# Program-order hints on weight splits limited to the attention phase, and a separate home for the first layer norm's scale and shift rows

A Trainium2 kernel in Tile, reviewed for correctness before it was run.

## The reference

~~~python
import math
import jax, jax.numpy as jnp
from jax import lax
import numpy as np
D_MODEL = 1024
BATCH = 1
SEQ = 512
DEPTH = 1
SB_HEADS = 16
SB_HEAD_DIM = 64
SB_WIDTH = SB_HEADS * SB_HEAD_DIM
CONV_CHANNELS = D_MODEL
CONV_WIDTH = 31
D_FF = 2816
Q_BLOCK = 128
N_SUBLAYERS = 3
N_MOD = 3
MACARON_WEIGHT = 0.5
DEEPNORM_ALPHA = (2.0 * DEPTH) ** 0.25
DEEPNORM_BETA = (8.0 * DEPTH) ** -0.25
LN_EPS = 1e-5
IN_SPLITS = (SB_WIDTH, SB_WIDTH, SB_WIDTH, CONV_CHANNELS, CONV_CHANNELS, D_MODEL, D_MODEL)
IN_WIDTH = sum(IN_SPLITS)
kernel_name = "hybrid_stickbreak_conformer_macaron_deepnorm_adaln"
def layer_norm(x, g, b):
    xf = x.astype(jnp.float32)
    mu = jnp.mean(xf, axis=-1, keepdims=True)
    var = jnp.mean(jnp.square(xf - mu), axis=-1, keepdims=True)
    y = (xf - mu) * lax.rsqrt(var + LN_EPS) * g.astype(jnp.float32) + b.astype(jnp.float32)
    return y.astype(x.dtype)
def swiglu(u, w_gu, w_down):
    a, g = jnp.split(u @ w_gu, 2, axis=-1)
    return (jax.nn.silu(a) * g) @ w_down
def stick_breaking_attention(q, k, v):
    seq = q.shape[2]
    scale = 1.0 / math.sqrt(q.shape[-1])
    outs = []
    for blk in range(seq // Q_BLOCK):
        start = blk * Q_BLOCK
        end = start + Q_BLOCK
        qb = q[:, :, start:end]
        kb = k[:, :, :end]
        vb = v[:, :, :end]
        z = jnp.einsum('bhqd,bhkd->bhqk', qb, kb).astype(jnp.float32) * scale
        t_idx = start + jnp.arange(Q_BLOCK)[:, None]
        s_idx = jnp.arange(end)[None, :]
        mask = s_idx < t_idx
        log_keep = jnp.where(mask, jax.nn.log_sigmoid(-z), 0.0)
        between = lax.cumsum(log_keep, axis=3, reverse=True) - log_keep
        log_w = jax.nn.log_sigmoid(z) + between
        w = jnp.where(mask, jnp.exp(log_w), 0.0)
        outs.append(jnp.einsum('bhqk,bhkd->bhqd', w.astype(vb.dtype), vb))
    return jnp.concatenate(outs, axis=2)
def conformer_conv(a, b, w_dw, b_dw, g, beta):
    h = a * jax.nn.sigmoid(b)
    h = lax.conv_general_dilated(
        h, w_dw[:, None, :].astype(h.dtype), window_strides=(1,),
        padding=[(CONV_WIDTH - 1, 0)], dimension_numbers=('NWC', 'WIO', 'NWC'),
        feature_group_count=CONV_CHANNELS) + b_dw
    return jax.nn.silu(layer_norm(h, g, beta))
def setup_inputs(seed: int = 0) -> dict:
    key = jax.random.key(seed)
    ks = jax.random.split(key, 32)
    L, D, C = DEPTH, D_MODEL, CONV_CHANNELS
    def nrm(k, shape, std):
        return jax.random.normal(k, shape, jnp.float32) * std
    x = nrm(ks[0], (BATCH, SEQ, D), 1.0)
    c = nrm(ks[1], (BATCH, D), 1.0)
    w_ada = nrm(ks[2], (L, D, N_SUBLAYERS * N_MOD * D), 0.5 * D ** -0.5)
    b_ada = nrm(ks[3], (L, N_SUBLAYERS * N_MOD * D), 0.02)
    ffn1_w_gu = nrm(ks[4], (L, D, 2 * D_FF), D ** -0.5)
    ffn1_w_down = nrm(ks[5], (L, D_FF, D), D_FF ** -0.5 * DEEPNORM_BETA)
    ln1_g = 1.0 + nrm(ks[6], (L, D), 0.02)
    ln1_b = nrm(ks[7], (L, D), 0.02)
    w_qk = nrm(ks[8], (L, D, 2 * SB_WIDTH), D ** -0.5)
    w_v = nrm(ks[9], (L, D, SB_WIDTH), D ** -0.5 * DEEPNORM_BETA)
    w_rest = nrm(ks[10], (L, D, 2 * C + 2 * D), D ** -0.5)
    w_in = jnp.concatenate([w_qk, w_v, w_rest], axis=-1)
    w_sb_out = nrm(ks[11], (L, SB_WIDTH, D), SB_WIDTH ** -0.5 * DEEPNORM_BETA)
    conv_w = nrm(ks[12], (L, CONV_WIDTH, C), CONV_WIDTH ** -0.5)
    conv_b = nrm(ks[13], (L, C), 0.02)
    conv_ln_g = 1.0 + nrm(ks[14], (L, C), 0.02)
    conv_ln_b = nrm(ks[15], (L, C), 0.02)
    w_conv_out = nrm(ks[16], (L, C, D), C ** -0.5 * DEEPNORM_BETA)
    w_out = nrm(ks[17], (L, D, D), D ** -0.5 * DEEPNORM_BETA)
    ln2_g = 1.0 + nrm(ks[18], (L, D), 0.02)
    ln2_b = nrm(ks[19], (L, D), 0.02)
    ffn2_w_gu = nrm(ks[20], (L, D, 2 * D_FF), D ** -0.5)
    ffn2_w_down = nrm(ks[21], (L, D_FF, D), D_FF ** -0.5 * DEEPNORM_BETA)
    ln3_g = 1.0 + nrm(ks[22], (L, D), 0.02)
    ln3_b = nrm(ks[23], (L, D), 0.02)
    return {"x": x, "c": c, "w_ada": w_ada, "b_ada": b_ada,
            "ffn1_w_gu": ffn1_w_gu, "ffn1_w_down": ffn1_w_down, "ln1_g": ln1_g, "ln1_b": ln1_b,
            "w_in": w_in, "w_sb_out": w_sb_out, "conv_w": conv_w, "conv_b": conv_b,
            "conv_ln_g": conv_ln_g, "conv_ln_b": conv_ln_b, "w_conv_out": w_conv_out,
            "w_out": w_out, "ln2_g": ln2_g, "ln2_b": ln2_b,
            "ffn2_w_gu": ffn2_w_gu, "ffn2_w_down": ffn2_w_down, "ln3_g": ln3_g, "ln3_b": ln3_b}
def reference(x, c, w_ada, b_ada, ffn1_w_gu, ffn1_w_down, ln1_g, ln1_b, w_in, w_sb_out,
              conv_w, conv_b, conv_ln_g, conv_ln_b, w_conv_out, w_out, ln2_g, ln2_b,
              ffn2_w_gu, ffn2_w_down, ln3_g, ln3_b):
    bsz, seq, _ = x.shape
    split_idx = list(np.cumsum(IN_SPLITS)[:-1])
    for l in range(DEPTH):
        mod = (jax.nn.silu(c) @ w_ada[l] + b_ada[l]).reshape(bsz, N_SUBLAYERS * N_MOD, 1, D_MODEL)
        sh1, sc1, g1, sh2, sc2, g2, sh3, sc3, g3 = [mod[:, i] for i in range(N_SUBLAYERS * N_MOD)]
        u = x * (1.0 + sc1) + sh1
        x = layer_norm(DEEPNORM_ALPHA * x + g1 * (MACARON_WEIGHT * swiglu(u, ffn1_w_gu[l], ffn1_w_down[l])),
                       ln1_g[l], ln1_b[l])
        u = x * (1.0 + sc2) + sh2
        q, k, v, glu_a, glu_b, gate_a, gate_b = jnp.split(u @ w_in[l], split_idx, axis=-1)
        heads = lambda t: t.reshape(bsz, seq, SB_HEADS, SB_HEAD_DIM).transpose(0, 2, 1, 3)
        y_sb = stick_breaking_attention(heads(q), heads(k), heads(v))
        y_sb = y_sb.transpose(0, 2, 1, 3).reshape(bsz, seq, SB_WIDTH) @ w_sb_out[l]
        y_conv = conformer_conv(glu_a, glu_b, conv_w[l], conv_b[l], conv_ln_g[l], conv_ln_b[l]) @ w_conv_out[l]
        merged = jax.nn.sigmoid(gate_a) * y_sb + jax.nn.sigmoid(gate_b) * y_conv
        x = layer_norm(DEEPNORM_ALPHA * x + g2 * (merged @ w_out[l]), ln2_g[l], ln2_b[l])
        u = x * (1.0 + sc3) + sh3
        x = layer_norm(DEEPNORM_ALPHA * x + g3 * (MACARON_WEIGHT * swiglu(u, ffn2_w_gu[l], ffn2_w_down[l])),
                       ln3_g[l], ln3_b[l])
    return x
_first_inputs = setup_inputs
def setup_inputs(seed=0):
    import zlib
    import numpy as np
    out = dict(_first_inputs(seed))
    spreads = {}
    factors = {'b_ada': 8.0,
     'ln1_g': 7.331,
     'ln1_b': 7.658,
     'conv_b': 31.946,
     'conv_ln_g': 64.0,
     'conv_ln_b': 64.0,
     'ln2_g': 8.377,
     'ln2_b': 8.154,
     'ln3_g': 7.988,
     'ln3_b': 8.228}
    for name, (base, spread) in spreads.items():
        noise = np.random.default_rng([zlib.crc32(name.encode()), seed]).standard_normal(out[name].shape)
        drawn = base * np.exp(spread * noise) if base else spread * noise
        out[name] = __import__('jax').numpy.asarray(drawn.astype(out[name].dtype))
    for name, factor in factors.items():
        out[name] = (out[name] * factor).astype(out[name].dtype)
    return out
_drawn_inputs = setup_inputs
def setup_inputs(seed=0):
    import zlib
    import numpy as np
    out = dict(_drawn_inputs(seed))
    spreads = {}
    factors = {'conv_ln_g': 16.776,
     'conv_ln_b': 16.498,
     'ln3_g': 7.613,
     'ln3_b': 7.911,
     'w_sb_out': 3.355}
    for name, (base, spread) in spreads.items():
        noise = np.random.default_rng([zlib.crc32(name.encode()), seed]).standard_normal(out[name].shape)
        drawn = base * np.exp(spread * noise) if base else spread * noise
        out[name] = __import__('jax').numpy.asarray(drawn.astype(out[name].dtype))
    for name, factor in factors.items():
        out[name] = (out[name] * factor).astype(out[name].dtype)
    return out
~~~

## The kernel before

This version passed the check below.

~~~python
from contextlib import ExitStack
import concourse.bass as bass
import concourse.tile as tile
from concourse import mybir
from concourse._compat import with_exitstack
F32 = mybir.dt.float32
F32R = mybir.dt.float32r
BF16 = mybir.dt.bfloat16
AF = mybir.ActivationFunctionType
ALU = mybir.AluOpType
PSUM = bass.MemoryType.PSUM
P = 128
S = 512
D = 1024
KC = D // P
NT = S // P
FF = 2816
NF = FF // P
NH = 16
DH = 64
CW = 31
NFIRST = 8
SEG = 2
RES = 4
LATE_AT = (0, 1)
FIRST_DVE = (1, 3)
PIECES = ((0, 512), (512, 1024))
LAG = 2
ADA = 3
TH = 3
AHEAD = 3
CONV_PACE = 2.4
NH_BUF = 4
ALPHA = 2.0 ** 0.25
EPS = 1e-5
QSCALE = 0.125
@with_exitstack
def decoder_block(ctx: ExitStack, tc: tile.TileContext, a: dict, out: bass.AP):
    nc = tc.nc
    core = ctx.enter_context(tc.tile_pool(name="core", bufs=1))
    wts = ctx.enter_context(tc.tile_pool(name="wts", bufs=1))
    banks = {}
    def open_pool(name, side="left", space=None):
        kw = {"space": space} if space is not None else {"side": side}
        cm = tc.tile_pool(name=name, bufs=1, reuse_waits="tile", **kw)
        return cm, cm.__enter__()
    def close_pool(cm):
        cm.__exit__(None, None, None)
    def open_banks(name, **bufs):
        if banks:
            close_pool(banks["cm"])
        banks["cm"], banks["pool"] = open_pool(name, space=PSUM)
        banks["bufs"] = bufs
    def bank(name, tag="ps"):
        return banks["pool"].tile([P, 512], F32, tag=tag, name=name, bufs=banks["bufs"][tag])
    open_banks("psum1", ps=8)
    cvec = core.tile([P, KC], F32, name="cvec")
    vec = core.tile([P, 13 * KC], F32, name="vec")
    sc = core.tile([P, KC], F32, name="silu_c")
    ones = core.tile([P, P], F32, tag="uf", name="ones", bufs=2)
    nc.gpsimd.memset(ones, 1.0)
    ident = core.tile([P, P], F32, name="ident")
    nc.gpsimd.affine_select(ident, ones, [[-1, P]], ALU.is_equal, 0.0, base=0, channel_multiplier=1)
    ones_r = core.tile([P, P], F32R, name="ones_r")
    nc.vector.tensor_copy(ones_r, ones)
    own_token = core.tile([P, S], BF16, name="own_token")
    nc.gpsimd.memset(own_token[:, 0 : S - P], 0.0)
    nc.gpsimd.affine_select(own_token[:, S - P : S], ones, [[1, P]], ALU.is_equal, 0.0, base=0, channel_multiplier=-1)
    mhalf = core.tile([P, 1], F32, name="mhalf")
    nc.gpsimd.memset(mhalf, -0.5)
    b0pair = vec[:, 0:16].rearrange("p (c two) -> p c two", two=2)
    ln_gT = {1: vec[:, 16:24], 2: vec[:, 32:40]}
    ln_bT = {1: vec[:, 24:32], 2: vec[:, 40:48]}
    cv_b = vec[:, 48:56]
    cln_g = vec[:, 56:64]
    cln_b = vec[:, 64:72]
    ada_bT = vec[:, 72:104]
    cv_w = core.tile([P, KC, CW], F32, name="cv_w")
    issued = {}
    def load(dst, src, chain=False):
        ins = nc.sync.dma_start(dst, src).ins
        if "last" in issued:
            tc.add_manual_dep(ins, issued["last"].name,
                              mybir.DependencyInfo(mybir.DependencyClass.NoSync, mybir.DependencyReason.DATA),
                              reason="first loads in order of use")
        if chain:
            issued["last"] = ins
    def split_w(raw, lo_eng):
        hi = wts.tile([P, 1024], F32R, align_bytes=256, tag="whi", name="whi", bufs=5)
        lo = wts.tile([P, 1024], F32R, align_bytes=256, tag="wlo", name="wlo", bufs=5)
        nc.scalar.copy(hi, raw)
        lo_eng.tensor_sub(lo, raw, hi.bitcast(F32))
        return hi, lo
    def raw_tile(src, chain=False):
        raw = wts.tile([P, 1024], F32, tag="raw", name="raw", bufs=3)
        load(raw, src, chain)
        return raw
    def load_w(src, lo_eng=None):
        return split_w(raw_tile(src), lo_eng or nc.gpsimd)
    def load_added(src):
        raw = raw_tile(src)
        hi = wts.tile([P, 1024], F32R, align_bytes=256, tag="whi", name="whi", bufs=5)
        lo = wts.tile([P, 1024], F32R, align_bytes=256, tag="wlo", name="wlo", bufs=5)
        tc.keep_in_program_order(nc.scalar.copy(hi, raw))
        tc.keep_in_program_order(nc.scalar.mul(lo, hi.bitcast(F32), -1.0))
        nc.gpsimd.dma_start(out=lo, in_=src, accum_op=ALU.add)
        return hi, lo
    def load_gated(src, G):
        raw = raw_tile(src)
        nc.gpsimd.tensor_mul(raw, raw, G)
        return split_w(raw, nc.vector)
    def dense(ps, w, u, c0=0, c1=S, k0=0, k1=KC):
        (wh, wl), (uh, ul) = w, u
        for k in range(k0, k1):
            ks = slice(k * P, (k + 1) * P)
            nc.tensor.matmul(ps[:, c0:c1], wh[:, ks], mov(uh, k)[:, c0:c1], start=(k == 0), stop=False)
            nc.tensor.matmul(ps[:, c0:c1], wh[:, ks], mov(ul, k)[:, c0:c1], start=False, stop=False)
            nc.tensor.matmul(ps[:, c0:c1], wl[:, ks], mov(uh, k)[:, c0:c1], start=False, stop=(k == KC - 1))
    def mov(u, k):
        return u[k] if isinstance(u, list) else u[:, k, :]
    def new_u():
        uh = core.tile([P, KC, S], F32R, align_bytes=256, tag="uh", name="uh")
        ul = core.tile([P, KC, S], F32R, align_bytes=256, tag="ul", name="ul")
        return uh, ul
    background = []
    fetches = []
    def bg(n):
        for _ in range(min(n, len(background))):
            background.pop(0)()
    def prefetch(n):
        for _ in range(min(n, len(fetches))):
            fetches.pop(0)()
    def ada_ring(pool, n=ADA):
        def fetch(src):
            got = {}
            def issue():
                got["raw"] = pool.tile([P, D], F32, tag="ada", name="ada", bufs=n)
                load(got["raw"], src)
            fetches.append(issue)
            return got
        return fetch
    mods = {}
    def column_sums(parts, raw, crow):
        w = D // SEG
        for q in range(parts.shape[-1]):
            qs = slice(q * w, (q + 1) * w)
            nc.vector.scalar_tensor_tensor(raw[:, qs], raw[:, qs], 1.0, crow[:, qs], ALU.mult, ALU.mult,
                                           accum_out=parts[:, q : q + 1])
    def ada_columns(pool, ring, m, idx, crow):
        v = core.tile([P, KC], F32, name=f"mod_{m}")
        state = {}
        rows = [ring(a["ada_t"][idx, c]) for c in range(KC)]
        def step(c):
            if c == 0:
                state["parts"] = pool.tile([P, KC, SEG], F32, tag="parts", name="parts", bufs=2)
            column_sums(state["parts"][:, c, :], rows[c]["raw"], crow)
            if c == KC - 1:
                nc.vector.tensor_reduce(v, state["parts"], mybir.AxisListType.X, ALU.add)
                nc.vector.tensor_add(v, v, ada_bT[:, idx * KC : (idx + 1) * KC])
                mods[m] = v
        for c in range(KC):
            background.append(lambda c=c: step(c))
    def ada_row(pool, ring, home, m, idx, factor):
        g = home.tile([P, D], F32, name=f"mod_{m}")
        state = {}
        rows = [ring(a["ada_w"][idx, k]) for k in range(KC)]
        def step(k):
            raw = rows[k]["raw"]
            if k == 0:
                load(g, a["ada_b"][idx : idx + 1, :].broadcast_to([P, D]))
                state["acc"] = pool.tile([P, D], F32, tag="r", name="acc", bufs=2)
                nc.vector.tensor_scalar_mul(state["acc"], raw, sc[:, 0:1])
            else:
                acc = state["acc"]
                nc.vector.scalar_tensor_tensor(acc, raw, sc[:, k : k + 1], acc, ALU.mult, ALU.add)
        def end():
            acc = state["acc"]
            ah = pool.tile([P, D], F32R, tag="r", name="ah", bufs=2)
            nc.scalar.copy(ah, acc)
            for h in range(2):
                hs = slice(h * 512, (h + 1) * 512)
                al = core.tile([P, 512], F32R, tag="uf", name="al", bufs=2)
                nc.vector.tensor_sub(al, acc[:, hs], ah[:, hs].bitcast(F32))
                ps = bank(f"ps_{m}_{h}")
                nc.tensor.matmul(ps, ones_r, ah[:, hs], start=True, stop=False)
                nc.tensor.matmul(ps, ones_r, al, start=False, stop=True)
                nc.vector.tensor_add(g[:, hs], g[:, hs], ps)
            if factor != 1.0:
                nc.scalar.mul(g, g, factor)
            mods[m] = g
        for k in range(KC):
            background.append(lambda k=k: step(k))
        background.append(end)
        fetches.append(lambda: None)
    def affine_vectors(which, msc, msh):
        A = core.tile([P, KC], F32, name=f"A{which}")
        B = core.tile([P, KC], F32, name=f"B{which}")
        nc.vector.scalar_tensor_tensor(A, mods[msc], 1.0, ln_gT[which], ALU.add, ALU.mult)
        nc.vector.scalar_tensor_tensor(B, mods[msc], 1.0, ln_bT[which], ALU.add, ALU.mult)
        nc.vector.tensor_add(B, B, mods[msh])
        return A, B
    x_t = {}
    def residual_stats(pool, t, banks_t):
        r = pool.tile([P, D], F32, tag="r", name="r", bufs=2)
        st = pool.tile([P, 2, 6], F32, tag="st", name="st", bufs=2)
        for i, (c0, c1) in enumerate(PIECES):
            h, cs = c0 // 512, slice(c0, c1)
            nc.vector.tensor_add(r[:, cs], banks_t[h][:, c0 - h * 512 : c1 - h * 512], x_t[t][:, cs])
            nc.vector.bn_stats(st[:, i, :], r[:, cs])
        mv = pool.tile([P, 2], F32, tag="mv", name="mv", bufs=2)
        nc.vector.bn_aggr(mv, st)
        ve = pool.tile([P, 1], F32, tag="ve", name="ve", bufs=2)
        nc.vector.tensor_scalar_add(ve, mv[:, 1:2], EPS)
        rstd = pool.tile([P, 1], F32, tag="rstd", name="rstd", bufs=2)
        nc.gpsimd.tensor_tensor(rstd, ve, mhalf, ALU.pow)
        return r, mv, rstd
    def normalize(pool, t, banks_t):
        r, mv, rstd = residual_stats(pool, t, banks_t)
        n = core.tile([P, D], F32, tag=f"x{t}", name=f"n{t}")
        nc.vector.tensor_scalar(n, r, mv[:, 0:1], rstd, ALU.subtract, ALU.mult)
        x_t[t] = n
    def modulate(t, A, B, u):
        n = x_t[t]
        uh, ul = u
        ts_ = slice(t * P, (t + 1) * P)
        for h in range(2):
            ps = bank("ps_tr", "z" if t < NT - 1 else ("pw", "po")[h]) if "z" in banks["bufs"] else bank("ps_tr")
            for c in range(4):
                cc = 4 * h + c
                nc.tensor.transpose(ps[:, c * P : (c + 1) * P], n[:, cc * P : (cc + 1) * P], ident)
            uf = core.tile([P, 4, P], F32, tag="uf", name="uf", bufs=2)
            for c in range(4):
                cc = 4 * h + c
                nc.scalar.activation(uf[:, c, :], ps[:, c * P : (c + 1) * P], AF.Identity,
                                     bias=B[:, cc : cc + 1], scale=A[:, cc : cc + 1])
            dst = uh[:, 4 * h : 4 * h + 4, ts_]
            nc.scalar.copy(dst, uf)
            nc.vector.tensor_sub(ul[:, 4 * h : 4 * h + 4, ts_], uf, dst.bitcast(F32))
    late = []
    def layer_norm_to_u(pool, t, banks_t, A, B, u):
        normalize(pool, t, banks_t)
        late.append(lambda: modulate(t, A, B, u))
        if 1 <= t <= 2:
            late.pop(0)()
    def finish_x(which):
        row = {}
        def fetch(v):
            row[v] = raw_tile(a[f"ln{which}_{v}"].broadcast_to([P, D]))
            nc.scalar.mul(row[v], row[v], ALPHA)
        def apply(t, v):
            if t == 0:
                fetch(v)
            op = nc.gpsimd.tensor_mul if v == "g" else nc.gpsimd.tensor_add
            tc.keep_in_program_order(op(x_t[t], x_t[t], row[v]))
        return [lambda t=t, v=v: apply(t, v) for v in "gb" for t in range(NT)]
    def ln_rows(pool, which):
        rows = []
        for v in "gb":
            row = pool.tile([P, D], F32, tag="ln" + v, name="ln" + v)
            load(row, a[f"ln{which}_{v}"].broadcast_to([P, D]))
            rows.append(row)
        return rows
    def layer_norm_out(pool, t, banks_t, rows):
        r, mv, rstd = residual_stats(pool, t, banks_t)
        o = core.tile([P, D], F32, tag=f"x{t}", name="o")
        g, b = rows
        dve_from = {0: 512, 1: 512, 2: 512}.get(t, 0)
        if dve_from:
            cs = slice(D - dve_from, D)
            shift = pool.tile([P, 1], F32, tag="shift", name="shift", bufs=2)
            nc.vector.scalar_tensor_tensor(shift, mv[:, 0:1], -1.0, rstd, ALU.mult, ALU.mult)
            nc.scalar.activation(o[:, cs], r[:, cs], AF.Identity, bias=shift, scale=rstd)
            nc.gpsimd.tensor_mul(o[:, cs], o[:, cs], g[:, cs])
            nc.gpsimd.tensor_add(o[:, cs], o[:, cs], b[:, cs])
            nc.sync.dma_start(out[t * P : (t + 1) * P, cs], o[:, cs])
        for c0 in range(0, D - dve_from, 512):
            cs = slice(c0, c0 + 512)
            nc.vector.scalar_tensor_tensor(o[:, cs], r[:, cs], mv[:, 0:1], g[:, cs], ALU.subtract, ALU.mult)
            nc.vector.scalar_tensor_tensor(o[:, cs], o[:, cs], rstd, b[:, cs], ALU.mult, ALU.add)
            nc.sync.dma_start(out[t * P : (t + 1) * P, cs], o[:, cs])
    def down(nk, part, w_src, G, tok_done):
        acc = [[bank(f"y{t}{h}") for h in range(2)] for t in range(NT)]
        def products(k, t, w, s, pieces):
            (wh, wl), (sh, sl) = w, s
            tsl = slice(t * P, (t + 1) * P)
            for i, (st, wt) in enumerate(((sh, wh), (sh, wl), (sl, wh))):
                for c0, c1 in pieces:
                    h = c0 // 512
                    nc.tensor.matmul(acc[t][h][:, c0 - h * 512 : c1 - h * 512], st[:, tsl], wt[:, c0:c1],
                                     start=(k == 0 and i == 0 and c0 % 512 == 0),
                                     stop=(k == nk - 1 and i == 2 and c1 % 512 == 0))
        for k in range(nk - RES):
            n = 1 + (k % 4 == 0)
            prefetch(n)
            w = load_gated(w_src(k), G)
            s = part(k)
            for t in range(NT):
                products(k, t, w, s, PIECES)
            bg(n)
        last = [(k, load_gated(w_src(k), G), part(k)) for k in range(nk - RES, nk)]
        for t in range(NT):
            for piece in PIECES:
                for k, w, s in last:
                    products(k, t, w, s, (piece,))
            tok_done(t, acc[t])
    def dense_group(names, srcs, u, first, tags=None):
        ws = [load_w(s, nc.vector if first and i in FIRST_DVE else None) for i, s in enumerate(srcs)]
        pss = [bank(n, tag) for n, tag in zip(names, tags or ["ps"] * len(names))]
        if first:
            for c in range(2):
                for i, (ps, w) in enumerate(zip(pss, ws)):
                    dense(ps, w, u, c * 256, c * 256 + 256)
                    if c == 0 and i in LATE_AT and late:
                        late.pop(0)()
        else:
            for ps, w in zip(pss, ws):
                dense(ps, w, u)
        return pss
    def ffn(which, u, wgu, wdn, gate, first_done, tok_done):
        with tc.tile_pool(name=f"ffn{which}", bufs=1, reuse_waits="tile") as fp:
            sF = [None] * NF
            def gated(j, pa, pg):
                s = fp.tile([P, S], F32, tag="sF", name=f"sF{j}", bufs=NF)
                nc.scalar.activation(s, pa, AF.Silu)
                nc.vector.tensor_mul(s, s, pg)
                sF[j] = s
            j = first_done(gated, fp)
            while j < NF:
                first = which == 2 and j < 2
                n = 1 + j % 2 if which == 1 else 1
                prefetch(n)
                pairs = [j, j + 1] if first else [j]
                names = [f"h{i}{x}" for i in pairs for x in "ag"]
                srcs = [a[wgu][i, x] for i in pairs for x in range(2)]
                pss = dense_group(names, srcs, u, first)
                for q, i in enumerate(pairs):
                    gated(i, pss[2 * q], pss[2 * q + 1])
                j += len(pairs)
                bg(n)
                if which == 1 and j > NF - 2 * NT and j % 2:
                    load_x(j // 2 - (NF // 2 - NT))
            def part(f):
                sh = fp.tile([P, S], F32R, align_bytes=256, tag="sh", name="sh", bufs=RES + 1)
                sl = fp.tile([P, S], F32R, align_bytes=256, tag="sl", name="sl", bufs=RES + 1)
                nc.scalar.copy(sh, sF[f])
                nc.vector.tensor_sub(sl, sF[f], sh.bitcast(F32))
                return sh, sl
            down(NF, part, lambda f: a[wdn][f], mods[gate], tok_done)
    u1 = new_u()
    ln1_cm, lnp = open_pool("ln1")
    crow = lnp.tile([P, D], F32, name="crow")
    nc.sync.dma_start(crow, a["c"].broadcast_to([P, D]))
    nc.gpsimd.dma_start(vec[:, 0 : 2 * KC], a["vecs"][:, 0 : 2 * KC])
    nc.scalar.activation(crow, crow, AF.Silu)
    b1 = core.tile([P, KC, 2], F32, name="b1")
    def first_group(gated, fp):
        pss = [bank(f"first{i}") for i in range(NFIRST)]
        uh, ul = u1
        def in_turn(ins):
            tc.keep_in_program_order(ins)
        for k in range(KC):
            parts = fp.tile([P, 2, SEG], F32, tag="parts0", name="parts0", bufs=2)
            xc = fp.tile([P, S], F32, tag="sF", name="xT", bufs=NF)
            load(xc, a["xT"][k], True)
            raw = None if k == 0 else raw_tile(a["gu1_first"][k], True)
            rts = []
            for x in range(2):
                for h in range(2):
                    rt = fp.tile([P, S], F32, tag="sF", name="ada0", bufs=NF)
                    load(rt, a["ada0"][k, x, :, h * 512 : (h + 1) * 512], True)
                    rts.append(rt)
            if k == 0:
                raw = raw_tile(a["gu1_first"][k], True)
            wh = wts.tile([P, 1024], F32R, align_bytes=256, tag="whi", name="whi", bufs=5)
            wl = wts.tile([P, 1024], F32R, align_bytes=256, tag="wlo", name="wlo", bufs=5)
            if k:
                in_turn(nc.scalar.copy(wh, raw))
            for x in range(2):
                for h in range(2):
                    rt = rts[2 * x + h]
                    in_turn(nc.vector.scalar_tensor_tensor(rt, rt, 1.0, crow[:, h * 512 : (h + 1) * 512], ALU.mult,
                                                           ALU.mult, accum_out=parts[:, x, h : h + 1]))
            m = fp.tile([P, 2], F32, tag="m0", name="m0", bufs=2)
            in_turn(nc.vector.tensor_reduce(m, parts, mybir.AxisListType.X, ALU.add))
            if k == 0:
                in_turn(nc.vector.tensor_scalar_add(b1[:, :, 0:1], b0pair[:, :, 0:1], 1.0))
                in_turn(nc.vector.tensor_copy(b1[:, :, 1:2], b0pair[:, :, 1:2]))
            in_turn(nc.vector.tensor_add(m, m, b1[:, k, :]))
            uf = fp.tile([P, S], F32, tag="sF", name="uf0", bufs=NF)
            if k == 0:
                in_turn(nc.vector.tensor_scalar(uf, xc, m[:, 0:1], m[:, 1:2], ALU.mult, ALU.add))
                in_turn(nc.scalar.copy(wh, raw))
            else:
                in_turn(nc.scalar.activation(uf, xc, AF.Identity, bias=m[:, 1:2], scale=m[:, 0:1]))
                in_turn(nc.vector.tensor_sub(wl, raw, wh.bitcast(F32)))
            in_turn(nc.vector.tensor_copy(uh[:, k, :], uf))
            in_turn(nc.vector.tensor_sub(ul[:, k, :], uf, uh[:, k, :].bitcast(F32)))
            if k == 0:
                in_turn(nc.vector.tensor_sub(wl, raw, wh.bitcast(F32)))
            for i, ps in enumerate(pss):
                cs = slice(i * P, (i + 1) * P)
                nc.tensor.matmul(ps, wh[:, cs], uh[:, k, :], start=(k == 0), stop=False)
                nc.tensor.matmul(ps, wh[:, cs], ul[:, k, :], start=False, stop=False)
            for i, ps in enumerate(pss):
                cs = slice(i * P, (i + 1) * P)
                nc.tensor.matmul(ps, wl[:, cs], uh[:, k, :], start=False, stop=(k == KC - 1))
        load(cvec, a["cT"])
        load(vec[:, 2 * KC :], a["vecs"][:, 2 * KC :])
        load(cv_w, a["conv_w"])
        nc.scalar.activation(sc, cvec, AF.Silu)
        for q in range(NFIRST // 2):
            gated(q, pss[2 * q], pss[2 * q + 1])
        ring = ada_ring(lnp)
        ada_row(lnp, ring, lnp, "g1", 0, 0.5)
        ada_row(lnp, ring, core, "g2", 1, 1.0)
        ada_columns(lnp, ring, "sh2", 0, crow)
        ada_columns(lnp, ring, "sc2", 1, crow)
        ada_columns(lnp, ring, "sh3", 2, crow)
        ada_columns(lnp, ring, "sc3", 3, crow)
        return NFIRST // 2
    state = {}
    def tok_done1(t, banks_t):
        if t == 0:
            state["ab"] = affine_vectors(1, "sc2", "sh2")
            state["u"] = new_u()
        layer_norm_to_u(lnp, t, banks_t, *state["ab"], state["u"])
    def load_x(t):
        xt = core.tile([P, D], F32, tag=f"x{t}", name=f"x{t}")
        load(xt, a["x"][t])
        nc.scalar.mul(xt, xt, ALPHA)
        x_t[t] = xt
    def begin1(gated, fp):
        return first_group(gated, fp)
    ffn(1, u1, "gu1", "dn1", "g1", begin1, tok_done1)
    close_pool(ln1_cm)
    u2 = state["u"]
    slow = finish_x(1)
    open_banks("psum2", ps=3, z=2, pw=2, po=1)
    cv_cm, cvp = open_pool("mixconv", "right")
    g_cm, gp = open_pool("mixgate", "right")
    y_cm, yp = open_pool("mixy", "right")
    at_cm, ap_ = open_pool("mixa", "left")
    ysb = []
    cacc = []
    gates = {}
    qk = {}
    vq = {}
    def conv_tasks(j, h, acc):
        accs = [acc, core.tile([P, S], F32, tag="uf", name="cacc2", bufs=2)]
        def tap(i):
            o = accs[i % 2]
            hv = h[:, i : i + S]
            if i == 0:
                ins = nc.vector.tensor_scalar(o, hv, cv_w[:, j, 0:1], cv_b[:, j : j + 1], ALU.mult, ALU.add)
            elif i == 1:
                ins = nc.vector.tensor_scalar_mul(o, hv, cv_w[:, j, 1:2])
            else:
                ins = nc.vector.scalar_tensor_tensor(o, hv, cv_w[:, j, i : i + 1], o, ALU.mult, ALU.add)
            tc.keep_in_program_order(ins)
        for i in range(CW):
            background.append(lambda i=i: tap(i))
        background.append(lambda: nc.vector.tensor_add(acc, acc, accs[1]))
    def parts_of(ps, name, bufs):
        hi = ap_.tile([P, S], F32R, tag=name + "h", name=name + "h", bufs=bufs)
        lo = ap_.tile([P, S], F32R, tag=name + "l", name=name + "l", bufs=bufs)
        nc.scalar.copy(hi, ps)
        nc.vector.tensor_sub(lo, ps, hi.bitcast(F32))
        return hi, lo
    def half_dense(st, name, ks, done):
        if ks == 0:
            st["ps"] = bank(name)
        dense(st["ps"], st["w"], u2, 0, S, ks * 4, ks * 4 + 4)
        if ks == 1:
            done(st["ps"])
    def tile_tasks(src, name, done):
        st = {}
        return [(lambda: st.update(w=load_added(src)), lambda: half_dense(st, name, 0, done)),
                (None, lambda: half_dense(st, name, 1, done))]
    def set_qk(j, x, ps):
        qk[j, x] = parts_of(ps, x, 2)
    def qk_tasks(j):
        out_ = []
        for x, col in (("q", 0), ("k", 8)):
            out_ += tile_tasks(a["w_in"][col + j], x, lambda ps, x=x: set_qk(j, x, ps))
        return out_
    def glu_done(j, pa, pb):
        h = gp.tile([P, CW - 1 + S], F32, tag="g", name="h", bufs=NH_BUF)
        nc.gpsimd.memset(h[:, 0 : CW - 1], 0.0)
        nc.scalar.activation(h[:, CW - 1 :], pb, AF.Sigmoid)
        nc.vector.tensor_mul(h[:, CW - 1 :], h[:, CW - 1 :], pa)
        acc = cvp.tile([P, S], F32, tag="cacc", name=f"cacc{j}", bufs=KC)
        cacc.append(acc)
        conv_tasks(j, h, acc)
    def glu_tasks(j):
        st = {}
        return (tile_tasks(a["w_in"][24 + j], "glua", lambda ps: st.update(a=ps))
                + tile_tasks(a["w_in"][32 + j], "glub", lambda ps: glu_done(j, st["a"], ps)))
    def gate_done(name, j, ps):
        g = homes[name].tile([P, S], F32, tag=name, name=f"{name}{j}", bufs=KC)
        nc.scalar.activation(g, ps, AF.Sigmoid)
        gates[name, j] = g
    def gate_tasks(name, j):
        col = {"ga": 40, "gb": 48}[name]
        return tile_tasks(a["w_in"][col + j], name, lambda ps: gate_done(name, j, ps))
    def v_tasks(q):
        st = {}
        def block(t):
            if t == 0:
                st["h"] = ap_.tile([P, NT, 256], F32R, tag="vh", name="vh", bufs=2)
                st["l"] = ap_.tile([P, NT, 256], F32R, tag="vl", name="vl", bufs=2)
                vq[q] = (st["h"], st["l"])
            if t % 2 == 0:
                st["ps"] = bank("psv")
            ps = st["ps"]
            o = ps[:, (t % 2) * 256 : (t % 2) * 256 + 256]
            tsl = slice(t * P, (t + 1) * P)
            for k in range(KC):
                wh, wl = st["w"][k // 4]
                cs = slice((k % 4) * 256, (k % 4) * 256 + 256)
                nc.tensor.matmul(o, u2[0][:, k, tsl], wh[:, cs], start=(k == 0), stop=False)
                nc.tensor.matmul(o, u2[0][:, k, tsl], wl[:, cs], start=False, stop=False)
                nc.tensor.matmul(o, u2[1][:, k, tsl], wh[:, cs], start=False, stop=(k == KC - 1))
            if t % 2 == 1:
                dst = st["h"][:, t - 1 : t + 1, :]
                pv = ps.rearrange("p (t e) -> p t e", t=2)
                nc.scalar.copy(dst, pv)
                nc.vector.tensor_sub(st["l"][:, t - 1 : t + 1, :], pv, dst.bitcast(F32))
        def fetch():
            st["w"] = [load_added(a["w_v"][q, h]) for h in range(2)]
        return [(fetch if t == 0 else None, lambda t=t: block(t)) for t in range(NT)]
    past = [ap_.tile([P, (tb + 1) * P], F32, name=f"nb{tb}") for tb in range(NT)]
    weights = [ap_.tile([P, (tb + 1) * P], F32, name=f"be{tb}") for tb in range(NT)]
    for tb in range(NT):
        nc.gpsimd.memset(weights[tb][:, (tb + 1) * P - 1 :], 0.0)
    unit = {}
    def att_scores(i):
        j, hh, tb = i // 8, (i // 4) % 2, i % 4
        (qh, ql), (kh, kl) = qk[j, "q"], qk[j, "k"]
        rs = slice(hh * DH, (hh + 1) * DH)
        n = (tb + 1) * P
        tsl = slice(tb * P, (tb + 1) * P)
        z = bank("z", "z")
        nc.tensor.matmul(z[:, :n], qh[rs, tsl], kh[rs, :n], start=True, stop=False)
        nc.tensor.matmul(z[:, :n], qh[rs, tsl], kl[rs, :n], start=False, stop=False)
        nc.tensor.matmul(z[:, :n], ql[rs, tsl], kh[rs, :n], start=False, stop=True)
        nb = past[tb]
        be = weights[tb]
        nc.scalar.activation(nb[:, :n], z[:, :n], AF.Sigmoid, scale=-QSCALE)
        nc.scalar.activation(be[:, : n - 1], z[:, : n - 1], AF.Sigmoid, scale=QSCALE)
        nc.vector.tensor_tensor_scan(
            nb[:, 1:n][:, ::-1], nb[:, 1:n][:, ::-1],
            own_token[:, S - n + 1 : S][:, ::-1], 0.0, ALU.mult, ALU.max)
        nc.gpsimd.tensor_mul(be[:, 0 : n - 1], be[:, 0 : n - 1], nb[:, 1:n])
        unit[i] = be
    def att_transpose(i):
        tb = i % 4
        n = (tb + 1) * P
        be = unit[i]
        pw = bank("pw", "pw")
        for sb in range(tb + 1):
            ss = slice(sb * P, (sb + 1) * P)
            nc.tensor.transpose(pw[:, ss], be[:, ss], ident)
        wh = ap_.tile([P, S], F32R, tag="wTh", name="wTh", bufs=2)
        wl = ap_.tile([P, S], F32R, tag="wTl", name="wTl", bufs=2)
        nc.scalar.copy(wh[:, :n], pw[:, :n])
        nc.vector.tensor_sub(wl[:, :n], pw[:, :n], wh[:, :n].bitcast(F32))
        unit[i] = (wh, wl)
    heads = {}
    def att_values(i):
        j, hh, tb = i // 8, (i // 4) % 2, i % 4
        vh, vl = vq[j // 2]
        wh, wl = unit.pop(i)
        rs = slice(hh * DH, (hh + 1) * DH)
        vs = slice((j % 2) * P + hh * DH, (j % 2) * P + (hh + 1) * DH)
        tsl = slice(tb * P, (tb + 1) * P)
        if tb == 0:
            heads["po"] = bank("po", "po")
            if hh == 0:
                ysb.append(yp.tile([P, S], F32, tag="yF", name=f"yF{j}", bufs=KC))
        po = heads["po"]
        for sb in range(tb + 1):
            ss = slice(sb * P, (sb + 1) * P)
            nc.tensor.matmul(po[0:DH, tsl], vh[:, sb, vs], wh[:, ss], start=(sb == 0), stop=False)
            nc.tensor.matmul(po[0:DH, tsl], vh[:, sb, vs], wl[:, ss], start=False, stop=False)
            nc.tensor.matmul(po[0:DH, tsl], vl[:, sb, vs], wh[:, ss], start=False, stop=(sb == tb))
        if tb == NT - 1:
            nc.scalar.copy(ysb[j][rs, :], po[0:DH, :])
    def run(tasks):
        for pre, products in tasks:
            if pre:
                pre()
            products()
    pq, pk, pa, pb = dense_group(["q", "k", "glua", "glub"], [a["w_in"][c] for c in (0, 8, 24, 32)], u2, True,
                                 ["ps", "ps", "ps", "pw"])
    set_qk(0, "q", pq)
    set_qk(0, "k", pk)
    glu_done(0, pa, pb)
    run(v_tasks(0))
    units = 8 * KC
    urgent, other = [], []
    for j in range(1, KC):
        urgent += [(8 * j - 2, f) for f in qk_tasks(j)]
        if j % 2 == 1 and j < 7:
            urgent += [(8 * j + 8, f) for f in v_tasks(j // 2 + 1)]
        other += glu_tasks(j)
    total = len(urgent) + len(other)
    pace = total / (units + LAG + 1)
    tasks, need = [], []
    nu = no = 0
    while nu + no < total:
        slack = min([(d + 1) * pace - len(tasks) - (x + 1 - nu) for x, (d, _) in enumerate(urgent) if x >= nu],
                    default=0)
        if nu < len(urgent) and (no == len(other) or slack < TH):
            tasks.append(urgent[nu][1])
            need.append(urgent[nu][0] // 8 + (1 if urgent[nu][0] % 8 else 0))
            nu += 1
        else:
            tasks.append(other[no])
            need.append(KC)
            no += 1
    done = fetched = 0
    def advance(to):
        nonlocal done, fetched
        while done < to:
            while fetched < min(done + AHEAD, len(tasks)):
                if tasks[fetched][0]:
                    tasks[fetched][0]()
                fetched += 1
            tasks[done][1]()
            done += 1
    for i in range(units + LAG + 1):
        if i < units:
            advance(max([done] + [x + 1 for x in range(done, len(tasks)) if need[x] <= i // 8]))
            att_scores(i)
        advance((i + 1) * len(tasks) // (units + LAG + 1))
        if i > LAG:
            att_values(i - LAG - 1)
        if LAG <= i < units + LAG:
            att_transpose(i - LAG)
        bg(int((i + 1) * CONV_PACE) - int(i * CONV_PACE))
    close_pool(at_cm)
    t_cm, mp = open_pool("mixt", "left")
    b_cm, bp = open_pool("mixb", "left")
    tF = []
    homes = {"ga": mp}
    def parts_t(srcs):
        hs, ls = [], []
        for j, src in enumerate(srcs):
            h_ = bp.tile([P, S], F32R, align_bytes=256, tag="ph", name=f"ph{j}", bufs=KC)
            l_ = bp.tile([P, S], F32R, align_bytes=256, tag="pl", name=f"pl{j}", bufs=KC)
            nc.scalar.copy(h_, src)
            nc.vector.tensor_sub(l_, src, h_.bitcast(F32))
            hs.append(h_)
            ls.append(l_)
        return hs, ls
    yp2 = parts_t(ysb)
    close_pool(y_cm)
    n_cm, homes["gb"] = open_pool("mixgb", "right")
    open_banks("psum3", ps=8)
    normed = {}
    def conv_normalize(t):
        tsl = slice(t * P, (t + 1) * P)
        st = bp.tile([P, 2, 6], F32, tag="cst", name="cst", bufs=2)
        n = [gp.tile([P, S], F32, tag="g", name="cn", bufs=NH_BUF) for _ in range(2)]
        pts = []
        for h in range(2):
            pt = bank("pt")
            for c in range(4):
                nc.tensor.transpose(pt[:, c * P : (c + 1) * P], cacc[4 * h + c][:, tsl], ident)
            nc.vector.bn_stats(st[:, h, :], pt)
            pts.append(pt)
        mv = bp.tile([P, 2], F32, tag="cmv", name="cmv", bufs=2)
        nc.vector.bn_aggr(mv, st)
        ve = bp.tile([P, 1], F32, tag="cve", name="cve", bufs=2)
        nc.vector.tensor_scalar_add(ve, mv[:, 1:2], EPS)
        rstd = bp.tile([P, 1], F32, tag="crs", name="crs", bufs=2)
        nc.gpsimd.tensor_tensor(rstd, ve, mhalf, ALU.pow)
        for h in range(2):
            nc.vector.tensor_scalar(n[h], pts[h], mv[:, 0:1], rstd, ALU.subtract, ALU.mult)
        normed[t] = n
    def conv_swish(t):
        tsl = slice(t * P, (t + 1) * P)
        n = normed[t]
        for h in range(2):
            pb = bank("ptb")
            for c in range(4):
                cc = 4 * h + c
                nc.tensor.transpose(pb[:, c * P : (c + 1) * P], n[h][:, c * P : (c + 1) * P], ident)
            for c in range(4):
                cc = 4 * h + c
                nc.scalar.activation(cacc[cc][:, tsl], pb[:, c * P : (c + 1) * P], AF.Silu,
                                     bias=cln_b[:, cc : cc + 1], scale=cln_g[:, cc : cc + 1])
    def sb_done(j, ps):
        t = gates["ga", j]
        nc.vector.tensor_mul(t, t, ps)
        tF.append(t)
    def merge_done(j, ps):
        g = gates["gb", j]
        nc.vector.tensor_mul(g, g, ps)
        nc.vector.tensor_add(tF[j], tF[j], g)
    def proj_tasks(name, w, u, j, done):
        st = {}
        def half(ks):
            if ks == 0:
                st["ps"] = bank(name)
            dense(st["ps"], st["w"], u, 0, S, ks * 4, ks * 4 + 4)
            if ks == 1:
                done(j, st["ps"])
        return [(lambda: st.update(w=load_added(w[j])), lambda: half(0)), (None, lambda: half(1))]
    def sb(j):
        return proj_tasks("ysb", a["w_sb"], yp2, j, sb_done)
    first_part = []
    for j in range(KC):
        first_part += gate_tasks("ga", j) + sb(j)
    for j in range(KC // 2):
        first_part += gate_tasks("gb", j)
    queue = first_part + [t for j in range(KC // 2, KC) for t in gate_tasks("gb", j)]
    def advance_b(n):
        nonlocal done, fetched
        for _ in range(n):
            while fetched < min(done + AHEAD, len(queue)):
                if queue[fetched][0]:
                    queue[fetched][0]()
                fetched += 1
            queue[done][1]()
            done += 1
    done = fetched = 0
    taps = len(background)
    n1 = len(first_part) - 2
    for i in range(len(first_part)):
        advance_b(1)
        bg(min(n1, i + 1) * taps // n1 - min(n1, i) * taps // n1)
        if i % 2 and slow:
            slow.pop(0)()
    assert not background
    conv_normalize(0)
    advance_b(1)
    conv_normalize(1)
    conv_swish(0)
    advance_b(1)
    conv_normalize(2)
    conv_swish(1)
    advance_b(1)
    conv_normalize(3)
    conv_swish(2)
    advance_b(1)
    conv_swish(3)
    advance_b(len(queue) - done)
    cp2 = parts_t(cacc)
    for j in range(KC):
        run(proj_tasks("ycv", a["w_cv"], cp2, j, merge_done))
    close_pool(b_cm)
    close_pool(n_cm)
    close_pool(g_cm)
    close_pool(cv_cm)
    h_cm, hp = open_pool("mixh", "right")
    l_cm, lnp2 = open_pool("ln2", "left")
    def part2(k):
        h_ = hp.tile([P, S], F32R, align_bytes=256, tag="mh", name="mh", bufs=RES)
        l_ = hp.tile([P, S], F32R, align_bytes=256, tag="ml", name="ml", bufs=RES)
        nc.scalar.copy(h_, tF[k])
        nc.vector.tensor_sub(l_, tF[k], h_.bitcast(F32))
        return h_, l_
    def tok_done2(t, banks_t):
        if t == 0:
            state["ab"] = affine_vectors(2, "sc3", "sh3")
            state["u"] = new_u()
        layer_norm_to_u(lnp2, t, banks_t, *state["ab"], state["u"])
    down(KC, part2, lambda k: a["w_out"][k], mods["g2"], tok_done2)
    close_pool(l_cm)
    close_pool(t_cm)
    close_pool(h_cm)
    u3 = state["u"]
    with tc.tile_pool(name="ln3", bufs=1, reuse_waits="tile") as lnp3:
        ada_row(lnp3, ada_ring(lnp3, 2), lnp3, "g3", 2, 0.5)
        background.extend(finish_x(2))
        last = {}
        def tok_done3(t, banks_t):
            if t == 0:
                last["rows"] = ln_rows(lnp3, 3)
            layer_norm_out(lnp3, t, banks_t, last["rows"])
        ffn(2, u3, "gu2", "dn2", "g3", lambda gated, fp: 0, tok_done3)
    close_pool(banks["cm"])
def _layout(inputs):
    import numpy as np
    i = {k: np.asarray(v) for k, v in inputs.items()}
    def c(v):
        return np.ascontiguousarray(v)
    def tiles(w):
        n = w.shape[1] // P
        return c(w.reshape(KC, P, n, P).transpose(2, 1, 0, 3)).reshape(n, P, KC * P)
    def cols(v):
        return v.reshape(-1, P).T
    x = i["x"][0]
    ada = i["w_ada"][0].reshape(KC, P, 9, KC, P)
    ada_b = i["b_ada"][0].reshape(9, D)
    b0 = np.stack([cols(ada_b[1]), cols(ada_b[0])], axis=-1).reshape(P, 2 * KC)
    rows, columns = [2, 5, 8], [3, 4, 6, 7]
    ada_t = ada.transpose(2, 3, 4, 0, 1).reshape(9, KC, P, D)
    gu1 = i["ffn1_w_gu"][0].reshape(KC, P, 2, NF, P)
    first = gu1[:, :, :, : NFIRST // 2].transpose(0, 1, 3, 2, 4)
    vecs = [b0] + [cols(i[n][0]) for n in
                   ("ln1_g", "ln1_b", "ln2_g", "ln2_b", "conv_b", "conv_ln_g", "conv_ln_b")]
    vecs = np.concatenate(vecs + [cols(ada_b[n]) for n in columns], axis=1)
    w_in = i["w_in"][0]
    wv = w_in[:, 2048:3072].reshape(2, 4, P, 4, 256).transpose(3, 0, 2, 1, 4)
    def gu(w):
        return c(w.reshape(KC, P, 2, NF, P).transpose(3, 2, 1, 0, 4)).reshape(NF, 2, P, D)
    return {
        "cT": c(cols(i["c"][0])),
        "vecs": c(vecs),
        "conv_w": c(i["conv_w"][0].T.reshape(KC, P, CW).transpose(1, 0, 2)),
        "x": c(x.reshape(NT, P, D)),
        "xT": c(x.T.reshape(KC, P, S)),
        "c": c(i["c"][0].reshape(1, D)),
        "ada0": c(ada_t[[1, 0]].transpose(1, 0, 2, 3)),
        "ada_t": c(ada_t[columns]),
        "ada_w": c(ada[:, :, rows].transpose(2, 0, 1, 3, 4)).reshape(3, KC, P, D),
        "ada_b": c(ada_b[rows]),
        "gu1_first": c(first).reshape(KC, P, D),
        "gu1": gu(i["ffn1_w_gu"][0]),
        "dn1": c(i["ffn1_w_down"][0].reshape(NF, P, D)),
        "w_in": tiles(w_in),
        "w_v": c(wv).reshape(4, 2, P, D),
        "w_sb": tiles(i["w_sb_out"][0]),
        "w_cv": tiles(i["w_conv_out"][0]),
        "w_out": c(i["w_out"][0].reshape(KC, P, D)),
        "gu2": gu(i["ffn2_w_gu"][0]),
        "dn2": c(i["ffn2_w_down"][0].reshape(NF, P, D)),
        "ln1_g": c(i["ln1_g"]), "ln1_b": c(i["ln1_b"]),
        "ln2_g": c(i["ln2_g"]), "ln2_b": c(i["ln2_b"]),
        "ln3_g": c(i["ln3_g"]), "ln3_b": c(i["ln3_b"]),
    }
def kernel(**inputs):
    import concourse.bacc as bacc
    from concourse.bass_utils import run_bass_kernel_spmd
    arrays = {f"in_{k}": v for k, v in _layout(inputs).items()}
    nc = bacc.Bacc("TRN2", target_bir_lowering=False, num_devices=1)
    aps = {k[3:]: nc.dram_tensor(k, v.shape, mybir.dt.from_np(v.dtype), kind="ExternalInput").ap()
           for k, v in arrays.items()}
    out = nc.dram_tensor("out_0", (S, D), F32, kind="ExternalOutput").ap()
    with tile.TileContext(nc) as tc:
        decoder_block(tc, aps, out)
    r = run_bass_kernel_spmd(nc, [arrays], core_ids=[0])
    return r.results[0]["out_0"].reshape(1, S, D)
~~~

## The change

The weight loader `load_added` pins its two scalar-engine instructions in program order only while the attention phase is traced, so that in the later projection phase the scheduler may place them freely. The deferred scale and shift of the first layer norm stops borrowing a slot of the three-deep `raw` weight ring. It gets its own one-slot row in the `mixb` pool, so weight prefetch is not held up while gpsimd works through the rows. The local helper in the first group is renamed to `ordered` because the name `in_turn` now belongs to the switch.

~~~diff
--- before.py
+++ after.py
@@ -96,14 +96,17 @@
         load(raw, src, chain)
         return raw
     def load_w(src, lo_eng=None):
         return split_w(raw_tile(src), lo_eng or nc.gpsimd)
+    in_turn = {"on": False}
     def load_added(src):
         raw = raw_tile(src)
         hi = wts.tile([P, 1024], F32R, align_bytes=256, tag="whi", name="whi", bufs=5)
         lo = wts.tile([P, 1024], F32R, align_bytes=256, tag="wlo", name="wlo", bufs=5)
-        tc.keep_in_program_order(nc.scalar.copy(hi, raw))
-        tc.keep_in_program_order(nc.scalar.mul(lo, hi.bitcast(F32), -1.0))
+        for make in (lambda: nc.scalar.copy(hi, raw), lambda: nc.scalar.mul(lo, hi.bitcast(F32), -1.0)):
+            ins = make()
+            if in_turn["on"]:
+                tc.keep_in_program_order(ins)
         nc.gpsimd.dma_start(out=lo, in_=src, accum_op=ALU.add)
         return hi, lo
     def load_gated(src, G):
         raw = raw_tile(src)
@@ -241,12 +244,17 @@
         normalize(pool, t, banks_t)
         late.append(lambda: modulate(t, A, B, u))
         if 1 <= t <= 2:
             late.pop(0)()
-    def finish_x(which):
+    def finish_x(which, home=None):
         row = {}
         def fetch(v):
-            row[v] = raw_tile(a[f"ln{which}_{v}"].broadcast_to([P, D]))
+            src = a[f"ln{which}_{v}"].broadcast_to([P, D])
+            if home is None:
+                row[v] = raw_tile(src)
+            else:
+                row[v] = home["rows"].tile([P, D], F32, tag="lnrow", name="lnrow")
+                load(row[v], src)
             nc.scalar.mul(row[v], row[v], ALPHA)
         def apply(t, v):
             if t == 0:
                 fetch(v)
@@ -355,9 +363,9 @@
     b1 = core.tile([P, KC, 2], F32, name="b1")
     def first_group(gated, fp):
         pss = [bank(f"first{i}") for i in range(NFIRST)]
         uh, ul = u1
-        def in_turn(ins):
+        def ordered(ins):
             tc.keep_in_program_order(ins)
         for k in range(KC):
             parts = fp.tile([P, 2, SEG], F32, tag="parts0", name="parts0", bufs=2)
             xc = fp.tile([P, S], F32, tag="sF", name="xT", bufs=NF)
@@ -373,31 +381,31 @@
                 raw = raw_tile(a["gu1_first"][k], True)
             wh = wts.tile([P, 1024], F32R, align_bytes=256, tag="whi", name="whi", bufs=5)
             wl = wts.tile([P, 1024], F32R, align_bytes=256, tag="wlo", name="wlo", bufs=5)
             if k:
-                in_turn(nc.scalar.copy(wh, raw))
+                ordered(nc.scalar.copy(wh, raw))
             for x in range(2):
                 for h in range(2):
                     rt = rts[2 * x + h]
-                    in_turn(nc.vector.scalar_tensor_tensor(rt, rt, 1.0, crow[:, h * 512 : (h + 1) * 512], ALU.mult,
+                    ordered(nc.vector.scalar_tensor_tensor(rt, rt, 1.0, crow[:, h * 512 : (h + 1) * 512], ALU.mult,
                                                            ALU.mult, accum_out=parts[:, x, h : h + 1]))
             m = fp.tile([P, 2], F32, tag="m0", name="m0", bufs=2)
-            in_turn(nc.vector.tensor_reduce(m, parts, mybir.AxisListType.X, ALU.add))
+            ordered(nc.vector.tensor_reduce(m, parts, mybir.AxisListType.X, ALU.add))
             if k == 0:
-                in_turn(nc.vector.tensor_scalar_add(b1[:, :, 0:1], b0pair[:, :, 0:1], 1.0))
-                in_turn(nc.vector.tensor_copy(b1[:, :, 1:2], b0pair[:, :, 1:2]))
-            in_turn(nc.vector.tensor_add(m, m, b1[:, k, :]))
+                ordered(nc.vector.tensor_scalar_add(b1[:, :, 0:1], b0pair[:, :, 0:1], 1.0))
+                ordered(nc.vector.tensor_copy(b1[:, :, 1:2], b0pair[:, :, 1:2]))
+            ordered(nc.vector.tensor_add(m, m, b1[:, k, :]))
             uf = fp.tile([P, S], F32, tag="sF", name="uf0", bufs=NF)
             if k == 0:
-                in_turn(nc.vector.tensor_scalar(uf, xc, m[:, 0:1], m[:, 1:2], ALU.mult, ALU.add))
-                in_turn(nc.scalar.copy(wh, raw))
+                ordered(nc.vector.tensor_scalar(uf, xc, m[:, 0:1], m[:, 1:2], ALU.mult, ALU.add))
+                ordered(nc.scalar.copy(wh, raw))
             else:
-                in_turn(nc.scalar.activation(uf, xc, AF.Identity, bias=m[:, 1:2], scale=m[:, 0:1]))
-                in_turn(nc.vector.tensor_sub(wl, raw, wh.bitcast(F32)))
-            in_turn(nc.vector.tensor_copy(uh[:, k, :], uf))
-            in_turn(nc.vector.tensor_sub(ul[:, k, :], uf, uh[:, k, :].bitcast(F32)))
+                ordered(nc.scalar.activation(uf, xc, AF.Identity, bias=m[:, 1:2], scale=m[:, 0:1]))
+                ordered(nc.vector.tensor_sub(wl, raw, wh.bitcast(F32)))
+            ordered(nc.vector.tensor_copy(uh[:, k, :], uf))
+            ordered(nc.vector.tensor_sub(ul[:, k, :], uf, uh[:, k, :].bitcast(F32)))
             if k == 0:
-                in_turn(nc.vector.tensor_sub(wl, raw, wh.bitcast(F32)))
+                ordered(nc.vector.tensor_sub(wl, raw, wh.bitcast(F32)))
             for i, ps in enumerate(pss):
                 cs = slice(i * P, (i + 1) * P)
                 nc.tensor.matmul(ps, wh[:, cs], uh[:, k, :], start=(k == 0), stop=False)
                 nc.tensor.matmul(ps, wh[:, cs], ul[:, k, :], start=False, stop=False)
@@ -433,9 +441,10 @@
         return first_group(gated, fp)
     ffn(1, u1, "gu1", "dn1", "g1", begin1, tok_done1)
     close_pool(ln1_cm)
     u2 = state["u"]
-    slow = finish_x(1)
+    homes = {}
+    slow = finish_x(1, homes)
     open_banks("psum2", ps=3, z=2, pw=2, po=1)
     cv_cm, cvp = open_pool("mixconv", "right")
     g_cm, gp = open_pool("mixgate", "right")
     y_cm, yp = open_pool("mixy", "right")
@@ -589,8 +598,9 @@
         for pre, products in tasks:
             if pre:
                 pre()
             products()
+    in_turn["on"] = True
     pq, pk, pa, pb = dense_group(["q", "k", "glua", "glub"], [a["w_in"][c] for c in (0, 8, 24, 32)], u2, True,
                                  ["ps", "ps", "ps", "pw"])
     set_qk(0, "q", pq)
     set_qk(0, "k", pk)
@@ -637,13 +647,14 @@
             att_values(i - LAG - 1)
         if LAG <= i < units + LAG:
             att_transpose(i - LAG)
         bg(int((i + 1) * CONV_PACE) - int(i * CONV_PACE))
+    in_turn["on"] = False
     close_pool(at_cm)
     t_cm, mp = open_pool("mixt", "left")
     b_cm, bp = open_pool("mixb", "left")
     tF = []
-    homes = {"ga": mp}
+    homes.update(ga=mp, rows=bp)
     def parts_t(srcs):
         hs, ls = [], []
         for j, src in enumerate(srcs):
             h_ = bp.tile([P, S], F32R, align_bytes=256, tag="ph", name=f"ph{j}", bufs=KC)
~~~

## The check

The check is the build for the chip, then a run in the instruction-level simulator with its race detector on. The run must end, and the outputs must be finite and agree with the reference within bounds. The ways it can end:

A. it passes
B. a data race: two accesses to the same memory (SBUF, PSUM or DRAM) that nothing orders, a PSUM bank conflict among them
C. a semaphore race: a wait that different increments can meet, or an increment or clear that is not ordered with a wait and can change what the wait sees
D. deadlock or hang: instructions wait on each other for ever, whether the build finds the cycle, the simulator stops, or the run times out
E. NaN or inf turns up in an output or on the way
F. wrong values: finite, but they differ from the reference by more than the check allows
G. a read of memory that was never written or still holds another tile's data, or an access out of bounds
H. the build refuses the kernel: no space, an operand or instruction that the hardware rules do not allow, or a check of the builder such as low-precision accumulation
I. the chip stops the program with an error

## The review, before the run

**SBUF space (least trusted place).** `home["rows"].tile([P, D], F32, tag="lnrow", ...)` adds 4,096 bytes per partition to `mixb`. The totals below are bytes per partition, before the 256-byte alignments.
- `core` holds about 61,216: `uh` and `ul` 32,768, `x0..x3` 16,384, `mod_g2` 4,096, `uf` 4,096, and small tiles.
- `wts` holds 13 × 4,096 = 53,248.
- On the left, `mixt` is 16,384. `mixb` is 32,768 for `ph` and `pl`, about 320 for the statistics, and 4,096 for `lnrow`.
- On the right, `mixconv` is 16,384, `mixgate` is 4 × 2,176 = 8,704, and `mixy` (later `mixgb`) is 16,384.

The sum is about 209,504, against 212,992 for the 208 KiB that the Trainium skill's SBUF page gives as usable. The first FFN already needs about 209,248 (`ln1` 29,120 and `ffn1` 65,664) and it builds. The new peak is therefore only a few hundred bytes above an accepted one, with about 3 KB left.

**`lnrow` reuse.** The pool has `bufs=1`, so the "g" and "b" rows share one slot. The list is built `for v in "gb" for t in range(NT)`, so all four gpsimd multiplies by g are traced before the load of b. That load waits for them, and they need nothing from b. There is no cycle.

**`lnrow` lifetime.** `homes` is still empty when `finish_x(1, homes)` is called, but `home["rows"]` is read only inside `fetch`. The first `slow.pop(0)()` comes after `homes.update(ga=mp, rows=bp)`. `first_part` has 8 × 4 + 8 = 40 tasks, so odd trips give 20 chances for 8 entries, and the last runs at i = 15. `close_pool(b_cm)` comes much later.

**Memory under `mixb`.** It now reaches about 2.4 KB past the old end of `mixa`, over bytes last held by `ffn1`. The pools use `reuse_waits="tile"`. In the old version `ffn2` already crossed such a gap whose last owner was `ffn1`, and that version passed.

**Unpinned weight splits.** In `load_added`, `hi` is written by scalar from `raw`, `lo` by scalar from `hi`, and then the accumulating DMA rewrites `lo`. Those are tracked RAW and WAW dependencies on tiles. `keep_in_program_order` adds scheduling order and supplies none of these dependencies. The matmuls read `wl` after the DMA as before.

**Slot deadlock.** `raw` (3), `whi` (5) and `wlo` (5) are each first written in code order. `raw` n is free once `hi` n is copied and the accumulating DMA reads DRAM again, not `raw`. `lo` n needs a free slot of `wlo`, and so the matmuls of an earlier weight. Those need earlier weights, a PSUM slot taken in code order, and evacuations into `ga` and `gb`, which have 8 slots for 8 tiles. `AHEAD = 3` half-tasks means about two weights ahead. Splits hoisted into the attention tail come after all attention tiles of the same tags. Taking the rows out of `raw` removes a coupling between that ring and the pinned gpsimd operations.

**gpsimd order.** By data, the `x_t` multiplies and adds depend on the row, the earlier transposes and each other, never on a later weight. Accumulating DMAs queued behind them cannot be what they wait for.

**PSUM.** `psum3` keeps 8 banks of one tag. The order of `pt`, `ptb`, gate and projection tiles is unchanged, and so are the start and stop flags.

**Names.** Every `in_turn(...)` call in `first_group` became `ordered(...)`, so the dictionary is never called. The lambdas in `for make in (...)` run at once. `gate_done` looks up `homes` when called, and `ga` and `gb` are set by then. `finish_x(2)` keeps the `raw_tile` path.

**Numerics and initialisation.** The row is fully loaded by the broadcast DMA and then scaled by `ALPHA`, with the same shape and dtype as before. `x_t` still becomes ALPHA·(n·g + b). Every arithmetic operation is unchanged.

The remaining doubts are the few hundred bytes of SBUF and a build-time slot cycle under the freer schedule. The numbers and the slot order above argue against both.

A 88%, B 2%, C 1%, D 4%, E 0.5%, F 1%, G 1%, H 2%, I 0.5%

Forecast: A.

## The result

The version passed the check.

## An earlier try

An earlier version of this change deadlocked:

~~~text
DeadlockException: Deadlock detected!
Tile h_5791 (needed by I-5792, InstMemset from kernel.py::491) is waiting for a slot of tag 'g' of pool 'mixgate' (bufs=4); all of that tag's slots are held by h_3138, h_3956, h_4698, h_5440.
Tile raw_3337 (needed by I-3338, InstDMACopy from kernel.py::81) is waiting for a slot of tag 'raw' (without tag= or offset=, a tile's tag is its name) of pool 'wts' (bufs=3); all of that tag's slots are held by raw_3270, raw_3277, raw_3284.
If the tiles on a line above must be live at the same time, raise bufs= for their tag or give some of them another tag.
  line 847, in kernel: with tile.TileContext(nc) as tc:
~~~

From that version to this one:

~~~diff
--- before.py
+++ after.py
@@ -102,9 +102,9 @@
         raw = raw_tile(src)
         hi = wts.tile([P, 1024], F32R, align_bytes=256, tag="whi", name="whi", bufs=5)
         lo = wts.tile([P, 1024], F32R, align_bytes=256, tag="wlo", name="wlo", bufs=5)
-        steps = [nc.scalar.copy(hi, raw), nc.scalar.mul(lo, hi.bitcast(F32), -1.0)]
-        if in_turn["on"]:
-            for ins in steps:
+        for make in (lambda: nc.scalar.copy(hi, raw), lambda: nc.scalar.mul(lo, hi.bitcast(F32), -1.0)):
+            ins = make()
+            if in_turn["on"]:
                 tc.keep_in_program_order(ins)
         nc.gpsimd.dma_start(out=lo, in_=src, accum_op=ALU.add)
         return hi, lo
@@ -245,10 +245,15 @@
         late.append(lambda: modulate(t, A, B, u))
         if 1 <= t <= 2:
             late.pop(0)()
-    def finish_x(which):
+    def finish_x(which, home=None):
         row = {}
         def fetch(v):
-            row[v] = raw_tile(a[f"ln{which}_{v}"].broadcast_to([P, D]))
+            src = a[f"ln{which}_{v}"].broadcast_to([P, D])
+            if home is None:
+                row[v] = raw_tile(src)
+            else:
+                row[v] = home["rows"].tile([P, D], F32, tag="lnrow", name="lnrow")
+                load(row[v], src)
             nc.scalar.mul(row[v], row[v], ALPHA)
         def apply(t, v):
             if t == 0:
@@ -437,7 +442,8 @@
     ffn(1, u1, "gu1", "dn1", "g1", begin1, tok_done1)
     close_pool(ln1_cm)
     u2 = state["u"]
-    slow = finish_x(1)
+    homes = {}
+    slow = finish_x(1, homes)
     open_banks("psum2", ps=3, z=2, pw=2, po=1)
     cv_cm, cvp = open_pool("mixconv", "right")
     g_cm, gp = open_pool("mixgate", "right")
@@ -593,6 +599,7 @@
             if pre:
                 pre()
             products()
+    in_turn["on"] = True
     pq, pk, pa, pb = dense_group(["q", "k", "glua", "glub"], [a["w_in"][c] for c in (0, 8, 24, 32)], u2, True,
                                  ["ps", "ps", "ps", "pw"])
     set_qk(0, "q", pq)
@@ -625,13 +632,12 @@
     def advance(to):
         nonlocal done, fetched
         while done < to:
-            while fetched < min(done + AHEAD + 1, len(tasks)):
+            while fetched < min(done + AHEAD, len(tasks)):
                 if tasks[fetched][0]:
                     tasks[fetched][0]()
                 fetched += 1
             tasks[done][1]()
             done += 1
-    in_turn["on"] = True
     for i in range(units + LAG + 1):
         if i < units:
             advance(max([done] + [x + 1 for x in range(done, len(tasks)) if need[x] <= i // 8]))
@@ -647,7 +653,7 @@
     t_cm, mp = open_pool("mixt", "left")
     b_cm, bp = open_pool("mixb", "left")
     tF = []
-    homes = {"ga": mp}
+    homes.update(ga=mp, rows=bp)
     def parts_t(srcs):
         hs, ls = [], []
         for j, src in enumerate(srcs):
~~~

## Why

**Attention phase: the kept splits are those of the version before.** `load_added` is called only from `tile_tasks`, `v_tasks` and `proj_tasks`; `dense_group` uses `load_w`. `in_turn["on"] = True` stands before `dense_group`, so before `run(v_tasks(0))`, the first caller. The last trip reaches 67 × 68 // 67 = 68, so all 68 tasks are traced before the switch goes off. The lookahead is again `done + AHEAD`. Each instruction is made and kept before the next is made, as before the change.

**The earlier try fits this.** Its report numbers tiles and instructions with one counter ("raw_3337 (needed by I-3338").
- Take h_3138 as `glu_done(0)`. The rest of `glu_done(0)`, two loads, four value blocks and `att_scores(0)` end at 3269.
- One `load_added` takes 7 numbers, so raw_3270, raw_3277 and raw_3284 are glua, q and k of j = 1, fetched in trip 0 with lookahead 4.
- raw_3337 comes in trip 2: the first load of `v_tasks(1)`.

So the waiter stands after its three holders in code order. In `load_added` a raw tile's only reader is `nc.scalar.copy(hi, raw)`, and the glua copy is the first instruction of `load_added` that try kept in order. It never issued.

The other waiter, h_5791, stands after its four holders. Read in number order, they are the first four `glu_done` calls and it is the fifth. It needs the taps on one of them, such as h_3138, to finish. Those taps are kept too, and the first two were traced after the three fetches. This line looks like a consequence of the first.

**A likely cause, inferred.** That try made copy and mul first (`steps = [...]`) and kept them afterwards. If keeping ties an instruction behind what its engine has already been given, the copy stands behind its own mul, and the mul reads `hi`, which the copy writes. That is a cycle at exactly this place. The held h_3138 also suggests that keeping orders an instruction behind more than the kept ones of its own engine, because the taps need nothing from the stuck weights.

**Not settled.** The lookahead, the place of the switch and the order of keeping changed together, and no run separates them. What `keep_in_program_order` does inside is not shown. The move of the rows does not explain this report: the rows come after raw_3337 in code, and raw slots are taken in code order, so no row held one.

**Projection phase: free splits.** `hi` from `raw`, `lo` from `hi`, then `accum_op=ALU.add` onto `lo`: each step touches a tile of the step before, so Tile orders them without keeping. `raw`, `whi` and `wlo` are still taken in code order.

**`lnrow`, one slot.** The list is `for v in "gb" for t in range(NT)`. With `if i % 2 and slow`, the g multiplies are traced at i = 1, 3, 5 and 7, and row b is fetched at i = 9. The load of b waits only for earlier work. With the two `for` clauses swapped, row b would want the slot while three multiplies by g stood behind the kept add of b: a deadlock, if keeping holds those operations in code order (not run). Leaving `rows=bp` out of `homes.update` would stop the build at `home["rows"]` (not run).

**Memory.** The build found space for 4,096 more bytes per partition in `mixb`, and the race detector passed the reuse of those bytes. Whether the free splits would pass with the rows still in `raw` was not run.

## On a chip

The pass gives no speed on a chip. By the Trainium skill's DMA and SBUF pages, the accumulating loads issued from gpsimd need descriptors written by its cores, and a vector instruction in a 2-port mode can hold those up, so the gain from the freer schedule is open. No chip run is shown.

## The review in hindsight

The forecast was right. What carried it was the slot order: "`raw` (3), `whi` (5) and `wlo` (5) are each first written in code order", together with the g-before-b order for the single `lnrow` slot. The passed check bears out both, and that the space is enough; no byte total is shown.

There is one real gap. The review said of the keeping calls that they add scheduling order, and passed over the loop with "The lambdas in `for make in (...)` run at once". It did not observe that each instruction is kept before the next is made, nor that the switch goes on before `run(v_tasks(0))`, the first caller of `load_added`. Those two points, with the switch going off after the last attention task, show that the attention splits are kept as in the version that had passed. For the attention part that is a ground against a deadlock which the review did not give; the freed part still rests on the slot order.

## What to carry to other kernels

When an ordering hint becomes conditional, list every caller of the helper and check where the switch goes on and off against the first and last call. Keep each instruction right after it is made, as in the form that passed; a try that made two and kept them afterwards, among other changes, deadlocked. In a slot report, count the tile numbers back to code lines and, over all held tiles, find the earliest instruction in code order that never ran; the other lines, the first printed among them, may only be consequences.
